# A change to a kernel

A Trainium2 kernel in Tile for eight cores. Each change is traced through the code before it is run; then its result is given, and at the end why.

## The inputs

From the reference program:

~~~python
D_MODEL = 1024
BATCH = 1
SEQ = 512
DEPTH = 1
HEAD_DIM = 64
N_FOX_HEADS = 8
N_DIL_HEADS = 8
FOX_WIDTH = N_FOX_HEADS * HEAD_DIM
DIL_WIDTH = N_DIL_HEADS * HEAD_DIM
MIX_WIDTH = FOX_WIDTH + DIL_WIDTH
IN_WIDTH = 3 * FOX_WIDTH + N_FOX_HEADS + 3 * DIL_WIDTH
DILATION_PATTERNS = ((128, 1), (512, 4), (2048, 16))
Q_BLOCK = 128
RMS_EPS = 1e-6
NEG_INF = -1e30
PEER_HEADS = 8
PEER_NKEYS = 128
PEER_EXPERTS = PEER_NKEYS * PEER_NKEYS
PEER_TOPK = 16
PEER_QDIM = 256
PEER_HALF = PEER_QDIM // 2
PEER_CHUNK = 128
kernel_name = "hybrid_fox_dilated_peer_block"
_drawn_inputs = setup_float32
def setup_float32(seed: int = 0) -> dict:
    key = jax.random.key(0)
    ks = jax.random.split(key, 14)
    f32 = jnp.float32
    sd = D_MODEL ** -0.5
    x = jax.random.normal(ks[0], (BATCH, SEQ, D_MODEL), f32)
    norm1_g = 1.0 + 0.05 * jax.random.normal(ks[1], (DEPTH, D_MODEL), f32)
    w_in = jnp.concatenate([
        sd * jax.random.normal(ks[2], (DEPTH, D_MODEL, 3 * FOX_WIDTH), f32),
        0.1 * sd * jax.random.normal(ks[3], (DEPTH, D_MODEL, N_FOX_HEADS), f32),
        sd * jax.random.normal(ks[4], (DEPTH, D_MODEL, 3 * DIL_WIDTH), f32),
    ], axis=-1)
    b_forget = 3.0 + 0.1 * jax.random.normal(ks[5], (DEPTH, N_FOX_HEADS), f32)
    w_out = MIX_WIDTH ** -0.5 * jax.random.normal(ks[6], (DEPTH, MIX_WIDTH, D_MODEL), f32)
    norm2_g = 1.0 + 0.05 * jax.random.normal(ks[7], (DEPTH, D_MODEL), f32)
    peer_wq = sd * jax.random.normal(ks[8], (DEPTH, D_MODEL, PEER_HEADS * PEER_QDIM), f32)
    peer_subkeys = PEER_HALF ** -0.5 * jax.random.normal(ks[9], (DEPTH, PEER_HEADS, 2, PEER_NKEYS, PEER_HALF), f32)
    peer_u = sd * jax.random.normal(ks[10], (DEPTH, PEER_EXPERTS, D_MODEL), f32)
    peer_v = (PEER_HEADS ** -0.5) * jax.random.normal(ks[11], (DEPTH, PEER_EXPERTS, D_MODEL), f32)
    normf_g = 1.0 + 0.05 * jax.random.normal(ks[12], (D_MODEL,), f32)
    return {"x": x, "norm1_g": norm1_g, "w_in": w_in, "b_forget": b_forget, "w_out": w_out,
            "norm2_g": norm2_g, "peer_wq": peer_wq, "peer_subkeys": peer_subkeys,
            "peer_u": peer_u, "peer_v": peer_v, "normf_g": normf_g}
def setup_float32(seed=0):
    import zlib
    import numpy as np
    out = dict(_drawn_inputs(seed))
    spreads = {}
    factors = {'b_forget': 23.76}
    for name, (base, spread) in spreads.items():
        noise = np.random.default_rng([zlib.crc32(name.encode()), seed]).standard_normal(out[name].shape)
        drawn = base * np.exp(spread * noise) if base else spread * noise
        out[name] = __import__('jax').numpy.asarray(drawn.astype(out[name].dtype))
    for name, factor in factors.items():
        out[name] = (out[name] * factor).astype(out[name].dtype)
    return out
def setup_inputs():
    return {k: jnp.asarray(v).astype(jnp.bfloat16) for k, v in setup_float32(0).items()}
~~~

## The kernel

This version passes the check below. Parts that the changes do not touch are left out, as marked.

~~~python
import contextlib
import numpy as np
import ml_dtypes
from concourse import bass, mybir
F32 = mybir.dt.float32
BF = mybir.dt.bfloat16
U32 = mybir.dt.uint32
ALU = mybir.AluOpType
ACTF = mybir.ActivationFunctionType
AX = mybir.AxisListType
GROUPS = [list(range(8))]
ALL = ("core_a", "core_b", "hbm")
EPS = 1e-6
BIG = 1e30
def input_shard_spec():
    return {
        "b_forget": (None, ALL),
        "peer_wq": (None, None, ALL),
        "peer_subkeys": (None, ALL, None, None, None),
        "peer_u": (None, ALL, None),
        "peer_v": (None, ALL, None),
    }
def _dil_tables():
    dist = 384 + np.arange(128)[:, None] - np.arange(512)[None, :]
    mult = ((dist <= 128).astype(np.int32) + (dist % 4 == 0) + (dist % 16 == 0)) * (dist >= 0)
    out = np.empty((8, 128, 512), np.float32)
    for h in range(8):
        bias = np.log(np.maximum(mult, 1)) - 2.0 ** (-(h + 1)) * dist
        out[h] = -np.where(mult > 0, bias, -BIG)
    return out.reshape(8 * 128, 512)
def kernel(tc, ins, outs):
# ... lines 32 to 36 left out
    iot8 = np.tile(np.repeat(np.arange(128), 8), (128, 1))
    sel32 = (np.arange(128)[:, None] % 32 == np.arange(128)[None, :] % 32)
# ... lines 39 to 41 left out
    cf = np.tile(np.arange(128), (128, 2)).astype(np.uint32).view(np.float32)
# ... lines 43 to 52 left out
    with tc.sbuf_pool(name="const", bufs=1) as cp, tc.sbuf_pool(name="big", bufs=1) as bp, \
# ... lines 54 to 57 left out
        xs = [ov.tile([128, 2, 1024], BF, name=f"x_sb{h}", offset=32768 + 4096 * h) for h in range(2)]
        cbf_sb = cp.tile([128, 512], BF, name="cbf_sb")
        def load_x(t):
            nc.sync.dma_start(out=xs[t // 2][:, t % 2, :], in_=x[128 * t:128 * (t + 1), :])
# ... lines 62 to 66 left out
        grows = cp.tile([8, 128], BF, name="grows")
        nc.gpsimd.dma_start(out=grows[0:8, :], in_=ins["norm1_g"][0].rearrange("(o p) -> o p", p=128))
        g2row = cp.tile([1, 1024], BF, name="g2row")
        nc.gpsimd.dma_start(out=g2row[:], in_=ins["norm2_g"][0:1, :])
        g2p = cp.tile([1, 1024], BF, name="g2p")
# ... lines 72 to 74 left out
        bfor_b = cp.tile([128, 1], BF, name="bfor_b")
        nc.gpsimd.dma_start(out=bfor_b[:], in_=ins["b_forget"][0:1, :].broadcast_to([128, 1]))
        bfor = cp.tile([128, 1], F32, name="bfor")
        nc.gpsimd.tensor_copy(bfor[:], bfor_b[:])
        sel32 = cp.tile([128, 128], F32, name="sel32")
        nc.gpsimd.tensor_copy(sel32[:], cbf_sb[:, 384:512])
        w_sb = ov.tile([128, 8, 385], BF, name="w_sb", offset=57344)
        def load_w(i, c0, n):
            nc.sync.dma_start(out=w_sb[:, :, i:i + n],
                              in_=w_in[:, bass.ds(sp * n + c0, n)].rearrange("(o p) c -> p o c", p=128))
# ... lines 85 to 91 left out
        dil_sb = cp.tile([128, 512], F32, name="dil_sb")
        nc.sync.dma_start(out=dil_sb[:], in_=c_dil[bass.ds(sp * 128, 128), :])
        wo_sb = ov.tile([128, 8, 1024], BF, name="wo_sb", offset=98304)
        nc.sync.dma_start(out=wo_sb[0:64], in_=w_out[0:512, :].rearrange("(r p) d -> p r d", p=64))
        nc.sync.dma_start(out=wo_sb[64:128], in_=w_out[512:1024, :].rearrange("(r p) d -> p r d", p=64))
        xos = [bp.tile([32, 1024], BF, name=f"xo_sb{h}") for h in range(2)]
# ... lines 98 to 100 left out
        u_sb = [ov.tile([128, 16, 256], BF, name=f"u_sb{b}", offset=8192 * b) for b in range(4)]
        wq_sb = bp.tile([128, 8, 256], BF, name="wq_sb")
        sk_sb = bp.tile([128, 2, 128], BF, name="sk_sb")
        cf_sb = cp.tile([128, 256], F32, name="cf_sb")
        iotau_sb = cf_sb[:].bitcast(U32).rearrange("p (a b) -> p a b", a=2)
        gfb = cp.tile([16, 1024], BF, name="gfb")
        iota_sb = cp.tile([128, 128, 8], BF, name="iota_sb")
        def load_u(lo, hi, hold=None):
            for b in range(lo, hi):
                if hold is not None:
                    nc.gpsimd.tensor_copy(u_sb[b // 2][0:1, 8 * (b % 2), 0:1], hold)
                for g in range(4):
                    nc.sync.dma_start(out=u_sb[b // 2][32 * g:32 * g + 32, 8 * (b % 2):8 * (b % 2) + 8, :],
                                      in_=u_loc[256 * b:256 * (b + 1), 256 * g:256 * g + 256].rearrange(
                                          "(e j) w -> j e w", j=32))
        epsc = cp.tile([128, 1], F32, name="epsc")
        nc.vector.memset(epsc[:], EPS)
        warm = cp.tile([128, 512], BF, name="warm")
        nc.vector.memset(warm[:], 0.0)
        def warm_up(n, after=None):
            wps = psa.tile([128, 512], F32, name="wps", tag="psa")
            for _ in range(n):
                with (tc.issue_after(after.ins) if after is not None else contextlib.nullcontext()):
                    last = nc.tensor.matmul(wps[:], lhsT=warm[:, 0:128], rhs=warm[:], start=True, stop=True)
            return last
        warm_up(9)
        def pin(after):
            return tc.issue_after(after.ins) if after is not None else contextlib.nullcontext()
        def rms_rstd(dst, ssq, n):
            nc.scalar.activation(dst, ssq, ACTF.Ln, bias=epsc[0:n, :], scale=1.0 / 1024)
            nc.scalar.activation(dst, dst, ACTF.Exp, scale=-0.5)
        def norm1(h):
            xn = ov.tile([128, 2, 1024], BF, name=f"xn{h}", offset=40960 + 4096 * h)
            tps = [(psb if h and d else psa).tile([128, 4, 2, 128], BF, name="tp", tag="psb" if h and d else "psa")
                   for d in range(2)]
            for tl in range(2):
                xt = xs[h][:, tl, :]
                junk = ov.tile([128, 1024], BF, name="junk", offset=65536 + 2048 * (2 * h + tl))
                ss = cp.tile([128, 2], F32, name=f"ss{h}{tl}")
                rstd = cp.tile([128, 1], F32, name=f"rstd{h}{tl}")
# ... lines 141 to 150 left out
        def evac_g(dst, ps, d, act):
            if act:
                return nc.scalar.activation(dst, ps, ACTF.Copy, scale=gT[:, d:d + 1])
            else:
                return nc.vector.tensor_scalar(out=dst, in0=ps, scalar1=gT[:, d:d + 1], scalar2=None, op0=ALU.mult)
        xnTs = [ov.tile([128, 8, 256], BF, name=f"xnT{h}", offset=49152 + 4096 * h) for h in range(2)]
        def evac1(h, tps):
            for d in range(8):
                evac_g(xnTs[h][:, d, :], tps[d // 4][:, d % 4].rearrange("p t c -> p (t c)"), d, d // 4)
        qTs = [bp.tile([128, 256], BF, name=f"qT{h}") for h in range(2)]
        kTs = [bp.tile([128, 256], BF, name=f"kT{h}") for h in range(2)]
        def proj_qk(h, i, dst, after=None):
            ps = psb.tile([128, 256], F32, name="ps_qk", tag="psb")
            with pin(after):
                for d in range(8):
                    nc.tensor.matmul(ps[:], lhsT=w_sb[:, d, 128 * i:128 * i + 128], rhs=xnTs[h][:, d, :],
                                     start=(d == 0), stop=(d == 7))
            if h == 1:
                nc.scalar.activation(dst[:], ps[:], ACTF.Copy, scale=-0.125 if i == 0 else 1.0)
            elif i == 0:
                nc.vector.tensor_scalar(out=dst[:], in0=ps[:], scalar1=-0.125, scalar2=None, op0=ALU.mult)
            else:
                nc.vector.tensor_copy(dst[:], ps[:])
        cb = cp.tile([128, 512], F32, name="cb")
        def forget(h, after=None):
            z_ps = (psa if h else psu).tile([128, 256], F32, name="z_ps", tag="psa" if h else "psu")
# ... lines 177 to 179 left out
            az = wp.tile([128, 256], F32, name="az", bufs=1)
            zm = wp.tile([128, 256], F32, name="zm", bufs=1)
# ... lines 182 to 190 left out
        vaug = bp.tile([128, 4, 2, 65], BF, name="vaug")
        nc.gpsimd.memset(vaug[:, :, :, 64:65], 1.0)
        def proj_v(ts, pool, tag, copy, after=None):
            n = len(ts)
            v_ps = pool.tile([128, n, 128], F32, name="v_ps", tag=tag)
            with pin(after):
                for k, t in enumerate(ts):
                    for d in range(8):
                        last = nc.tensor.matmul(v_ps[:, k, :], lhsT=xnTs[t // 2][:, d, 128 * (t % 2):128 * (t % 2) + 128],
                                                rhs=w_sb[:, d, 256:384], start=(d == 0), stop=(d == 7))
            copy(vaug[:, ts[0]:ts[0] + n, :, 0:64], v_ps[:].rearrange("p t (a b) -> p t a b", a=2))
            return last
        def scores(qb, hd, after=None):
            W = 128 * (qb + 1)
            pr = slice(64 * hd, 64 * hd + 64)
            s_ps = psa.tile([128, 512], F32, name="s_ps", tag="psa")
# ... lines 207 to 216 left out
        os_ = [bp.tile([128, 2, 128], BF, name=f"o_sb{h}") for h in range(2)]
        lastexp = [None]
        lastred = [None]
        def att_p(qb, hd, s_ps, after=None, afterv=None):
            W = 128 * (qb + 1)
            s_sb = wp.tile([128, 512], F32, name="s_sb", bufs=3)
            nm = wp.tile([128, 1], F32, name="nm", bufs=4)
            bias = cb[:, 0:W] if hd == 0 else dil_sb[:, 512 - W:512]
            with pin(afterv):
                lastred[0] = nc.vector.tensor_tensor_reduce(out=s_sb[:, 0:W], in0=s_ps[:, 0:W], in1=bias, scale=1.0, scalar=3e38,
                                               op0=ALU.add, op1=ALU.min, accum_out=nm[:])
            p_sb = wp.tile([128, 512], BF, name="p_sb", bufs=4)
            with pin(after):
                lastexp[0] = nc.scalar.activation(p_sb[:, 0:W], s_sb[:, 0:W], ACTF.Exp, bias=nm[:], scale=-1.0)
            return p_sb
        def att_t(qb, p_sb, after=None, afterc=None):
            W = 128 * (qb + 1)
            pt_ps = pst.tile([128, 512], BF, name="pt_ps", tag="pst")
            with pin(after):
                for kb in range(qb + 1):
                    last = nc.tensor.transpose(pt_ps[:, 128 * kb:128 * kb + 128], p_sb[:, 128 * kb:128 * kb + 128],
                                               ident)
            pT = wp.tile([128, 512], BF, name="pT", bufs=3)
            with pin(afterc):
                nc.vector.tensor_copy(pT[:, 0:W], pt_ps[:, 0:W])
            return pT, last
        def att_o(qb, hd, pT, o_ps, after=None):
            with pin(after):
                for kb in range(qb + 1):
                    last = nc.tensor.matmul(o_ps[:, qb % 2, hd, :], lhsT=pT[:, 128 * kb:128 * kb + 128],
                                            rhs=vaug[:, kb, hd, :], start=(kb == 0), stop=(kb == qb))
            return last
        def att_z(h, o_ps, after=None):
            rz = wp.tile([128, 2, 2, 1], F32, name="rz", bufs=2)
            with pin(after):
                nc.vector.reciprocal(rz[:], o_ps[:, :, :, 64:65])
            return nc.vector.tensor_tensor(out=os_[h][:].rearrange("p t (a b) -> p t a b", a=2), in0=o_ps[:, :, :, 0:64],
                                    in1=rz[:].broadcast_to([128, 2, 2, 64]), op=ALU.mult)
        mxs = [ov.tile([16, 8, 2, 128], BF, name=f"mx{h}", offset=40960 + 4096 * h) for h in range(2)]
        xgs = [ov.tile([128, 2, 1024], BF, name=f"xg{h}", offset=49152 + 4096 * h) for h in range(2)]
        hs = [bp.tile([128, 256], F32, name=f"h_sb{h}") for h in range(2)]
        xn2s = [bp.tile([32, 1024], BF, name=f"xn2{h}") for h in range(2)]
        def e1(h):
            mx = mxs[h]
            with tc.collective(replica_groups=GROUPS, shared_outs=[mx[:]], sems=1, stream=f"e1{h}") as cc:
                inc = cc.remote_dma_broadcast_einops(mx[:], os_[h][:], remote_sem=cc.sems[0],
                                                     rearrange="R (S p) t h -> S p R t h")
                cc.wait_inc(cc.sems[0], inc, acquire=[mx[:]])
        lastmt = [None]
        def mix_t(h, after=None):
            mt_ps = pst.tile([128, 8, 2, 16], BF, name="mt_ps", tag="pst")
            with pin(after):
                for r in range(8):
                    for t in range(2):
                        last = nc.tensor.transpose(mt_ps[:, r, t, :], mxs[h][:, r, t, :], ident[0:16, 0:16])
            mT = bp.tile([128, 8, 32], BF, name=f"mT{h}")
            lastmt[0] = (nc.scalar.copy if h else nc.vector.tensor_copy)(mT[:], mt_ps[:].rearrange("p r t q -> p r (t q)"))
            return mT, last
        def out_proj(h, mT, after=None):
            hp = [psb.tile([128, 256], F32, name="h_ps", tag="psb") for n in range(2)]
            with pin(after):
                for c in range(4):
                    nc.tensor.matmul(hp[c // 2][32 * c:32 * c + 32, :], lhsT=ident[0:32, 0:32],
                                     rhs=xos[h][:, 256 * c:256 * c + 256], start=True, stop=False)
                for r in range(8):
                    for c in range(4):
                        lastp = nc.tensor.matmul(hp[c // 2][32 * c:32 * c + 32, :], lhsT=mT[:, r, :],
                                                 rhs=wo_sb[:, r, 256 * c:256 * c + 256], start=False, stop=(r == 7))
            return hp, lastp
        def norm2(h, hp, lastp, later=None, afterv=None):
            junk2 = wp.tile([128, 256], BF, name="junk2", bufs=1)
            sq = cp.tile([128, 1], F32, name=f"sq{h}")
# ... lines 289 to 291 left out
            sq_ps = pst.tile([128, 1], F32, name="sq_ps", tag="pst")
            if later:
                lastp = later(lastp)
            with tc.issue_after(lastp.ins):
                lastp = nc.tensor.matmul(sq_ps[:], lhsT=sel32[:], rhs=sq[:], start=True, stop=True)
            rstd2 = cp.tile([128, 1], F32, name=f"rstd2{h}")
            rms_rstd(rstd2[:], sq_ps[:], 128)
            for c in range(4):
# ... lines 300 to 302 left out
                if c > 1:
                    aft1 = nc.scalar.activation(dst, src, ACTF.Copy, scale=rstd2[pr, :])
                else:
                    with pin(afterv):
                        aft0 = nc.vector.tensor_scalar(out=dst, in0=src, scalar1=rstd2[pr, :],
                                                       scalar2=None, op0=ALU.mult)
            return lastp, aft0, aft1
        lasth = [None]
        def keep_h(h, hp, aft):
            with tc.issue_after(aft.ins):
                nc.scalar.copy(hs[h][0:64, :], hp[0][0:64, :])
                lasth[0] = nc.scalar.copy(hs[h][64:128, :], hp[1][64:128, :])
        def e2(h):
            xg = xgs[h]
            with tc.collective(replica_groups=GROUPS, shared_outs=[xg[:]], sems=1, stream=f"e2{h}") as cc:
                inc = cc.remote_dma_broadcast_einops(xg[:], xn2s[h][:], remote_sem=cc.sems[0],
                                                     repeat="R (t p) d -> S (R p) t d", sizes={"t": 2})
                cc.wait_inc(cc.sems[0], inc, acquire=[xg[:]])
        xTs = [bp.tile([128, 8, 256], BF, name=f"xT{h}") for h in range(2)]
        lastev = [None, None]
        def tok_t(h, after=None):
            with pin(after):
                for dd in range(4):
                    pool, tag = (psb, "psb") if (dd > 1) != (h == 1) else (psa, "psa")
                    tp = pool.tile([128, 2, 2, 128], BF, name="tp", tag=tag)
                    for e in range(2):
                        d = 2 * dd + e
                        for t in range(2):
                            last = nc.tensor.transpose(tp[:, e, t, :], xgs[h][:, t, 128 * d:128 * d + 128], ident)
                    for e in range(2):
                        d = 2 * dd + e
                        lastev[dd % 2] = evac_g(xTs[h][:, d, :], tp[:, e].rearrange("p t c -> p (t c)"), d + 8, dd % 2)
            return last
        uT = ov.tile([128, 16, 4, 128, 2], BF, name="uT", offset=65536)
        def u_block(i, after=None):
            with pin(after):
                src = u_sb[i // 4][:, 4 * (i % 4):4 * (i % 4) + 4, :].rearrange("p e w -> p (e w)").bitcast(U32)
                dst = uT[:, i].rearrange("p c e b -> p (c e b)").bitcast(U32)
                last = nc.vector.transpose(out=dst.rearrange("p (c e k) -> p e c k", c=4, e=4),
                                    in_=src.rearrange("p (e c k) -> p e c k", e=4, c=4))
            return last
        tps = norm1(0)
        tps1 = norm1(1)
        gps = pst.tile([128, 8], BF, name="gps", tag="pst")
        nc.tensor.transpose(gps[:], grows[:], ident[0:8, 0:8])
        gT = cp.tile([128, 16], F32, name="gT")
        nc.vector.tensor_copy(gT[:, 0:8], gps[:])
# ... lines 350 to 355 left out
        forget(0)
        proj_v([0, 1], psb, "psb", nc.vector.tensor_copy)
        o_a = psu.tile([128, 2, 2, 65], F32, name="o_ps", tag="psu")
        for hd in (1, 0):
            pt_ps = pst.tile([128, 3, 128], BF, name="pt_ps", tag="pst")
            pT = wp.tile([128, 512], BF, name="pT", bufs=3)
            for k in range(2):
                s_ps = sa[k] if hd else scores(1 - k, 0)[0]
                p_sb = att_p(1 - k, hd, s_ps)
                for kb in range(2 - k):
                    lastpt = nc.tensor.transpose(pt_ps[:, 2 * k + kb, :], p_sb[:, 128 * kb:128 * kb + 128], ident)
            nc.vector.tensor_copy(pT[:, 0:384], pt_ps[:].rearrange("p a b -> p (a b)"))
            att_o(1, hd, pT[:, 0:256], o_a)
# ... lines 369 to 372 left out
        sA, last = scores(3, 1)
        sB, last = scores(2, 1, last)
# ... lines 375 to 377 left out
        for g in range(4):
            nc.sync.dma_start(out=wq_sb[32 * g:32 * g + 32].rearrange("j (c b) k -> j c (b k)", b=2),
                              in_=wq_loc[256 * g:256 * g + 256, :].rearrange("(c j b) k -> j c (b k)", c=4, b=2))
        load_u(1, 2, os_[0][0:1, 0, 0:1])
        o_b = psu.tile([128, 2, 2, 65], F32, name="o_ps", tag="psu")
        mT, last = mix_t(0, last)
        pA = att_p(3, 1, sA, None, lastmt[0])
        pB = att_p(2, 1, sB)
        last = proj_v([2], psa, "psa", nc.scalar.copy, last)
        hp, last = out_proj(0, mT, last)
        last = proj_v([3], psa, "psa", nc.scalar.copy, last)
        sC, last = scores(3, 0, last)
        ha = norm2(0, hp, last)
        gps2 = pst.tile([128, 8], F32, name="gps2", tag="pst")
        last = ha[0]
        for d in range(8):
            with pin(last):
                last = nc.tensor.matmul(gps2[:, d:d + 1], lhsT=g2p[:, 128 * d:128 * d + 128], rhs=ident[0:1, 0:1],
                                        start=True, stop=True)
        nc.scalar.copy(gT[:, 8:16], gps2[:])
        sD, last = scores(2, 0, last)
        pC = att_p(3, 0, sC, ha[2])
        pD = att_p(2, 0, sD)
        keep_h(0, hp, lastexp[0])
        tA, last = att_t(3, pA, last)
        tB, last = att_t(2, pB, last)
        last = warm_up(2, last)
        tC, last = att_t(3, pC, last)
        last = att_o(3, 1, tA, o_b, last)
        last = att_o(2, 1, tB, o_b, last)
        tD, last = att_t(2, pD, last)
        last = att_o(3, 0, tC, o_b, last)
        last = lasta = att_o(2, 0, tD, o_b, last)
        e2(0)
        nc.gpsimd.tensor_copy(sk_sb[0:1, 0, 0:1], xn2s[0][0:1, 1023:1024])
        nc.sync.dma_start(out=sk_sb[:], in_=sk_loc.rearrange("h k d -> k h d"))
        nc.gpsimd.tensor_copy(cf_sb[0:1, 0:1], xn2s[0][0:1, 1023:1024])
        nc.sync.dma_start(out=cf_sb[:], in_=c_f[:, :])
        load_u(2, 3, xn2s[0][0:1, 1023:1024])
        v_sb = [ov.tile([128, 4, 1024], BF, name=f"v_sb{b}", offset=8192 * b) for b in range(4)]
        def load_v(b):
            nc.gpsimd.tensor_copy(v_sb[b][0:1, 0, 0:1], xTs[1][0:1, 0, 0:1] if b < 2 else rts[1][0:1, 1, 47:48])
            nc.sync.dma_start(out=v_sb[b][:], in_=v_loc[512 * b:512 * (b + 1), :].rearrange("(i p) d -> p i d", p=128))
        rects = [(0, 1, 16), (1, 1, 8), (2, 2, 5), (4, 4, 3), (8, 8, 1)]
        NC_ = sum(n * b for _, n, b in rects)
        rrs = []
        rts = []
        def route_q(half, q2, p, after=None, ds=range(8), ps=None):
            pool, tag = (pst, "pst") if p else (psu, "psu") if half else (psa, "psa")
            if ps is None:
                ps = pool.tile([128, 256], F32, name="ps_q2", tag=tag)
            with pin(after):
                for d in ds:
                    last = nc.tensor.matmul(ps[:], lhsT=wq_sb[:, d, 128 * p:128 * p + 128], rhs=xTs[half][:, d, :],
                                            start=(d == 0), stop=(d == 7))
            if 7 not in ds:
                return last, ps
            nc.scalar.copy(q2[:, p, :], ps[:])
            return last
        def route_s(half, q2, after):
            s_ps = pst.tile([128, 2, 2, 128], F32, name="sc_ps", tag="pst")
            with pin(after):
                for t in range(2):
                    for p in range(2):
                        last = nc.tensor.matmul(s_ps[:, t, p, :], lhsT=q2[:, p, 128 * t:128 * t + 128],
                                                rhs=skT[:, p, :], start=True, stop=True)
            return s_ps, last
        def route(half, s_ps, after=None, aftere=None, afterx=None, fill=None):
            vals = bp.tile([128, 2, 2, 16], F32, name="vals", bufs=2)
            for t in range(2):
                pk = wp.tile([128, 2, 128], F32, name="pk")
# ... lines 449 to 452 left out
                for p in range(2):
                    with pin(afterx if t and p else None):
                        nc.vector.max(out=vals[:, t, p, 0:8], in_=pk[:, p, :])
                    pk2 = wp.tile([128, 128], F32, name="pk2")
# ... lines 457 to 459 left out
            idx = bp.tile([128, 2, 2, 16], U32, name="idx", bufs=2)
# ... lines 461 to 469 left out
            dv = bp.tile([128, 2, 2, 16], F32, name="dv", bufs=2)
            nc.vector.tensor_tensor(out=dv[:], in0=vals[:], in1=vals[:, :, :, 0:1].broadcast_to([128, 2, 2, 16]),
                                    op=ALU.subtract)
            nc.vector.tensor_scalar(out=dv[:, :, 0, :], in0=dv[:, :, 0, :], scalar1=-0.015625, scalar2=None,
                                    op0=ALU.add)
            cd = bp.tile([128, 2, NC_], F32, name="cd", bufs=2)
            ci = bp.tile([128, 2, NC_], U32, name="ci", bufs=2)
            o = 0
            for a0, n, b in rects:
                src_a = dv[:, :, 0, a0:a0 + n].unsqueeze(3).broadcast_to([128, 2, n, b])
                src_b = dv[:, :, 1, 0:b].unsqueeze(2).broadcast_to([128, 2, n, b])
                ia = idx[:, :, 0, a0:a0 + n].unsqueeze(3).broadcast_to([128, 2, n, b])
                ib = idx[:, :, 1, 0:b].unsqueeze(2).broadcast_to([128, 2, n, b])
                dsti = slice(o, o + n * b)
                nc.vector.tensor_tensor(out=cd[:, :, dsti].rearrange("p t (a b) -> p t a b", a=n), in0=src_a,
# ... lines 485 to 490 left out
            top = bp.tile([128, 2, 16], F32, name="top", bufs=2)
# ... lines 492 to 494 left out
            for t in range(2):
                with pin(after):
                    nc.vector.max(out=top[:, t, 0:8], in_=cd[:, t, :])
                cd2 = wp.tile([128, NC_], F32, name="cd2")
# ... lines 499 to 501 left out
            ge = bp.tile([128, 2, 16], F32, name="ge", bufs=2)
            gz = bp.tile([128, 2], F32, name="gz", bufs=2)
            with pin(aftere):
                lastg = nc.scalar.activation(ge[:], top[:], ACTF.Exp)
            ids = bp.tile([128, 2, 2, 16], U32, name="ids", bufs=2)
            nc.vector.tensor_scalar(out=ids[:, 0], in0=top[:].bitcast(U32), scalar1=7, scalar2=127,
# ... lines 508 to 510 left out
            rt = bp.tile([128, 2, 48], BF, name="rt", bufs=2)
            nc.vector.tensor_copy(rt[:, :, 0:32].rearrange("p t (j k) -> p j t k", j=2), ids[:])
            rts.append(rt)
            if half == 0:
                route_z(0, ge, gz, rt)
            else:
                later.append(lambda: route_z(1, ge, gz, rt))
            return lastg, lastt
        later = []
        def route_z(half, ge, gz, rt):
            nc.vector.tensor_reduce(out=gz[:], in_=ge[:], axis=AX.X, op=ALU.add)
            nc.vector.reciprocal(gz[:], gz[:])
            nc.vector.tensor_tensor(out=rt[:, :, 32:48], in0=ge[:], in1=gz[:].unsqueeze(2).broadcast_to([128, 2, 16]),
                                    op=ALU.mult)
            rr = bp.tile([16, 8, 2, 48], BF, name="rr", bufs=2)
            with tc.collective(replica_groups=GROUPS, shared_outs=[rr[:]], sems=1, stream=f"e3{half}") as cc:
                inc = cc.remote_dma_broadcast_einops(rr[:], rt[:], remote_sem=cc.sems[0],
                                                     rearrange="R (S q) t f -> S q R t f")
                cc.wait_inc(cc.sems[0], inc, acquire=[rr[:]])
            rrs.append(rr)
        aTs = [ov.tile([128, 16, 256], BF, name=f"aT{h}", offset=32768 + 8192 * h) for h in range(2)]
        def hid_mm(h, i, after=None):
            pool, tag = (psb, "psb") if (h, i) == (0, 6) else (psa, "psa")
            ps = pool.tile([128, 2, 256], F32, name="hid_ps", tag=tag)
            with pin(after):
                for e in range(2):
                    for d in range(8):
                        last = nc.tensor.matmul(ps[:, e, :], lhsT=uT[:, i + e, d // 2, :, d % 2], rhs=xTs[h][:, d, :],
                                                start=(d == 0), stop=(d == 7))
            return ps, last
        def hid_g(h, i, ps, after=None):
            with pin(after):
                return nc.scalar.activation(aTs[h][:, i:i + 2, :], ps[:], ACTF.Gelu)
        def hid(h, i, after=None, afterg=None):
            ps, last = hid_mm(h, i, after)
            return last, hid_g(h, i, ps, afterg)
        grs = []
        ros = []
        def gates_ro(half, after):
            rr = rrs[half]
            ro_ps = pst.tile([128, 3, 2, 16], BF, name="ro_ps", tag="pst")
            rc = bp.tile([16, 2, 3, 8, 16], BF, name="rc", bufs=2)
            with pin(after):
                for t in range(2):
                    nc.gpsimd.tensor_copy(rc[:, t].rearrange("q j r k -> q r j k"),
                                          rr[:, :, t, :].rearrange("q r (j k) -> q r j k", j=3))
                    for j in range(3):
                        last = nc.tensor.transpose(ro_ps[:, j, t, :], rc[:, t, j].rearrange("q r k -> q (r k)"),
                                                   ident[0:16, 0:16])
            ro = bp.tile([128, 3, 32], BF, name="ro", bufs=2)
            nc.scalar.copy(ro[:], ro_ps[:].rearrange("p j t q -> p j (t q)"))
            ros.append(ro)
            return last
        def gates(half, after=None, mid=None):
            ro = ros[half]
            lastv = []
            gT_sb = ov.tile([128, 8, 16, 32], BF, name="gT_sb", offset=49152 + 8192 * half)
            for q in range(4):
                oh = wp.tile([128, 2, 128, 8], BF, name="oh", bufs=3)
                def bc(j):
                    return ro[:, j, 8 * q:8 * q + 8].unsqueeze(1).broadcast_to([128, 128, 8])
                with pin(after):
                    nc.vector.tensor_tensor(out=oh[:, 0], in0=iota_sb[:], in1=bc(0), op=ALU.is_equal)
                    nc.vector.tensor_tensor(out=oh[:, 1], in0=iota_sb[:], in1=bc(1), op=ALU.is_equal)
                lastv.append(nc.vector.tensor_tensor(out=oh[:, 1], in0=oh[:, 1], in1=bc(2), op=ALU.mult))
                if mid and q == 1:
                    mid()
                for g in range(2):
                    g_ps = psb.tile([128, 4, 128], F32, name="g_ps", tag="psb")
                    for tt in range(4):
                        t = 4 * g + tt
                        nc.tensor.matmul(g_ps[:, tt, :], lhsT=oh[:, 1, :, t], rhs=oh[:, 0, :, t],
                                         start=True, stop=True)
                    t0 = 8 * q + 4 * g
                    nc.any.tensor_copy(gT_sb[:, :, :, t0:t0 + 4].rearrange("p s i t -> p t (s i)"), g_ps[:])
            gr = ov.tile([128, 8, 16, 32], BF, name="gr", offset=98304 + 8192 * half)
            with tc.collective(replica_groups=GROUPS, shared_outs=[gr[:]], sems=1, stream=f"e4{half}") as cc:
                inc = cc.remote_dma_broadcast_einops(gr[:], gT_sb[:], remote_sem=cc.sems[0],
                                                     rearrange="R p S i t -> S p R i t")
                cc.wait_inc(cc.sems[0], inc, acquire=[gr[:]])
            grs.append(gr)
            return lastv
        zb = att_z(1, o_b)
        e1(1)
        load_u(3, 6, os_[1][0:1, 0, 0:1])
        last = tok_t(0, lasta)
        ul = lastev[0]
        for i in range(2):
            ul = u_block(i, ul)
        skT = bp.tile([128, 2, 128], BF, name="skT")
        skp = pst.tile([128, 2, 128], BF, name="skp", tag="pst")
        for p in range(2):
            with pin(last):
                last = nc.tensor.transpose(skp[:, p, :], sk_sb[:, p, :], ident)
        with pin(ul):
            ul = nc.vector.tensor_copy(skT[:], skp[:])
        for i in range(2, 6):
            ul = u_block(i, ul)
        q2a = bp.tile([128, 2, 256], BF, name="q2", bufs=2)
        last = route_q(0, q2a, 0, last)
        mT, last = mix_t(1, last)
        last, q2p = route_q(0, q2a, 1, last, range(4))
        hp, last = out_proj(1, mT, last)
        h0 = []
        def fill0(after):
            after = route_q(0, q2a, 1, after, range(4, 8), q2p)
            return after
        hb = norm2(1, hp, last, fill0, ul)
        keep_h(1, hp, hb[2])
        e2(1)
        nc.gpsimd.tensor_copy(iota_sb[0:1, 0, 0:1], xn2s[1][0:1, 1023:1024])
        nc.sync.dma_start(out=iota_sb[:], in_=c_iota[:, :].rearrange("p (c t) -> p c t", t=8))
        nc.sync.dma_start(out=gfb[:], in_=ins["normf_g"][:].unsqueeze(0).broadcast_to([16, 1024]))
        load_u(6, 8, xn2s[1][0:1, 1023:1024])
        sc, last = route_s(0, q2a, hb[0])
        h0, last = hid_mm(0, 0, last)
        h1, last = hid_mm(0, 2, last)
        last = tok_t(1, last)
        gl = hid_g(0, 0, h0, lasth[0])
        gl = hid_g(0, 2, h1, gl)
        q2b = bp.tile([128, 2, 256], BF, name="q2", bufs=2)
        last = route_q(1, q2b, 0, last)
        last = route_q(1, q2b, 1, last)
        last, gl = hid(0, 4, last, gl)
        gea, rtt = route(0, sc, ul, gl, lastev[0], (6, 8))
        sc, last = route_s(1, q2b, last)
        ul = rtt
        for i in range(10, 16):
            ul = u_block(i, ul)
        for k in range(3, 8):
            last, gl = hid(0, 2 * k, last, gea)
            if k == 7:
                last = gates_ro(0, last)
        last, gl = hid(1, 0, last, gl)
        gea, rtt = route(1, sc, ul, gl)
        gates(0, rtt, later[0])
        for b in range(4):
            load_v(b)
        for k in range(1, 8):
            h, lastg = hid(1, 2 * k, last, gea)
            last = h
            if k == 3:
                last = gates_ro(1, h)
                lastv = gates(1)
        h16 = ov.tile([16, 4, 1024], F32, name="h16", offset=49152)
        for t in range(4):
            for c in range(4):
                p0 = 32 * c + 16 * (t % 2)
                nc.sync.dma_start(out=h16[:, t, 256 * c:256 * c + 256], in_=hs[t // 2][p0:p0 + 16, :])
        for half in range(2):
            with pin(lastv[1 + 2 * half]):
                for i in range(16):
                    a = aTs[half][:, i, :].rearrange("p (t s q) -> p t s q", t=2, s=8)
                    nc.vector.tensor_tensor(out=a, in0=a,
                                            in1=grs[half][:, :, i, :].rearrange("p s (t q) -> p t s q", t=2),
                                            op=ALU.mult)
        with tc.issue_after(lastg.ins):
            nc.scalar.preload_act_table_set("natural_log_exp_and_others")
        cuts = [[0, 512, 1024]] * 3 + [[0, 512, 896, 1024]]
        pes = [ov.tile([128, 1024], BF, name=f"pe_sb{t}", offset=65536 + 8192 * t) for t in range(4)]
        rss = [ov.tile([128, 1024], BF, name=f"rs{t}", offset=67584 + 8192 * t) for t in range(4)]
        hfs = [ov.tile([16, 1024], F32, name=f"hf{t}", offset=98304 + 8192 * (t % 2)) for t in range(4)]
        hgs = [ov.tile([16, 1024], F32, name=f"hg{t}", offset=102400 + 8192 * (t % 2)) for t in range(4)]
        ssfs = [cp.tile([16, 3], F32, name=f"ssf{t}") for t in range(4)]
        def expert_out(t, n, after=None):
            cs = slice(cuts[t][n], cuts[t][n + 1])
            w = cs.stop - cs.start
            ps = psa.tile([128, 512], F32, name="pe_ps", tag="psa")
            with pin(after):
                for i in range(16):
                    last = nc.tensor.matmul(ps[:, 0:w], lhsT=aTs[t // 2][:, i, 128 * (t % 2):128 * (t % 2) + 128],
                                            rhs=v_sb[i // 4][:, i % 4, cs], start=(i == 0), stop=(i == 15))
            nc.scalar.copy(pes[t][:, cs], ps[:, 0:w])
            with tc.collective(replica_groups=GROUPS, shared_outs=[rss[t][:, cs]], sems=1, stream=f"e5{t}{n}") as cc:
                inc = cc.remote_dma_broadcast_einops(rss[t][:, cs], pes[t][:, cs], remote_sem=cc.sems[0],
                                                     rearrange="R (S p) d -> S (R p) d")
                cc.wait_inc(cc.sems[0], inc, acquire=[rss[t][:, cs]])
            return last
        def residual(t, n, after):
            cs = slice(cuts[t][n], cuts[t][n + 1])
            w = cs.stop - cs.start
            pool, tag = (pst, "pst") if n == 1 else (psu, "psu")
            rd = pool.tile([128, 512], F32, name="rd_ps", tag=tag)
            with pin(after):
                last = nc.tensor.matmul(rd[0:16, 0:w], lhsT=sel32[0:16, 0:16], rhs=h16[:, t, cs], start=True, stop=False)
            return rd, last
        bsums = [cp.tile([16, 1], F32, name=f"bsum{t}") for t in range(4)]
        def mean_in(t):
            if len(cuts[t]) == 4:
                nc.vector.tensor_tensor(out=ssfs[t][:, 0:1], in0=ssfs[t][:, 0:1], in1=ssfs[t][:, 1:2], op=ALU.add)
            return nc.vector.tensor_scalar(out=bsums[t][:], in0=ssfs[t][:, 0:1], scalar1=1.0 / 1024, scalar2=EPS,
                                           op0=ALU.mult, op1=ALU.add)
        def reduce_in(t, n, after, rd=None):
            cs = slice(cuts[t][n], cuts[t][n + 1])
            w = cs.stop - cs.start
            jf = wp.tile([16, 512], BF, name="jf")
            if rd is not None:
                with pin(after):
                    last = nc.tensor.matmul(rd[0:16, 0:w], lhsT=sel_sb[:, 0:16], rhs=rss[t][:, cs], start=False,
                                            stop=True)
                nc.scalar.activation(jf[:, 0:w], rd[0:16, 0:w], ACTF.Square, accum_out=ssfs[t][:, n:n + 1])
                if n == 1:
                    after = mean_in(t)
                with (pin(after) if n == 1 else contextlib.nullcontext()):
                    nc.vector.tensor_tensor(out=hgs[t][:, cs], in0=rd[0:16, 0:w], in1=gfb[:, cs], op=ALU.mult)
                return last
            rd = psb.tile([128, 512], F32, name="rd_ps", tag="psb")
            q = w // 4
            with pin(after):
                for c in range(4):
                    last = nc.tensor.matmul(rd[32 * c:32 * c + 32, 0:q], lhsT=sel_sb[:, 0:32],
                                            rhs=rss[t][:, cs.start + q * c:cs.start + q * c + q], start=True, stop=True)
            for c in range(4):
                cc_ = slice(cs.start + q * c, cs.start + q * c + q)
                nc.vector.tensor_tensor(out=hfs[t][:, cc_], in0=rd[32 * c:32 * c + 16, 0:q], in1=h16[:, t, cc_],
                                        op=ALU.add)
            nc.scalar.activation(jf[:, 0:w], hfs[t][:, cs], ACTF.Square, accum_out=ssfs[t][:, n:n + 1])
            nc.vector.tensor_tensor(out=hgs[t][:, cs], in0=hfs[t][:, cs], in1=gfb[:, cs], op=ALU.mult)
            return last
        def finish_tile(t):
            rf = wp.tile([16, 1], F32, name="rf")
            n = len(cuts[t]) - 2
            if n == 1:
                mean_in(t)
# ... lines 735 to 737 left out
            of = ov.tile([16, 1024], BF, name="of", offset=69632 + 8192 * t)
            nc.vector.tensor_scalar(out=of[:, 0:640], in0=hgs[t][:, 0:640], scalar1=rf[:], scalar2=None, op0=ALU.mult)
            nc.scalar.activation(of[:, 640:1024], hgs[t][:, 640:1024], ACTF.Copy, scale=rf[:])
            og = ov.tile([128, 1024], BF, name="og", offset=71680 + 8192 * t)
            with tc.collective(replica_groups=GROUPS, shared_outs=[og[:]], sems=1, stream=f"e6{t}") as cc:
                inc = cc.remote_dma_broadcast_einops(og[:], of[:], remote_sem=cc.sems[0],
                                                     repeat="R p d -> S (R p) d")
                cc.wait_inc(cc.sems[0], inc, acquire=[og[:]])
            nc.sync.dma_start(out=out[0, 128 * t:128 * t + 128, :], in_=og[:])
        for t in range(4):
            last = expert_out(t, 0)
            if t:
                last = reduce_in(t - 1, 0, last)
                last = reduce_in(t - 1, 1, last)
                finish_tile(t - 1)
            last = expert_out(t, 1)
        last = reduce_in(3, 0, last)
        last = expert_out(3, 2, last)
        rd2, last = residual(3, 2, last)
        rd1, last = residual(3, 1, last)
        last = reduce_in(3, 1, last, rd1)
# ... lines 759 to 761 left out
~~~

## The check

Each version is built for the chip and then run in the instruction-level simulator with its race detector on. The run must end, and the outputs must be finite and agree with the reference within bounds. A version can fail by a data race, a semaphore race, a deadlock, NaN or inf, wrong values, a read of memory that it has not written, or a refusal by the build. The simulator fills memory that was never written with NaN and refuses most reads of bytes that still belong to an earlier tile. Tile gives a tile its slot at its first write; tiles of one tag take their slots in the order in which the code first writes them, while other ready work may be reordered; a deadlock over slots is found when the kernel is built.

## Change 1, to the kernel above

~~~diff
--- before.py
+++ after.py
@@ -561,35 +561,45 @@
             nc.scalar.copy(ro[:], ro_ps[:].rearrange("p j t q -> p j (t q)"))
             ros.append(ro)
             return last
-        def gates(half, after=None, mid=None):
+        gTs = []
+        def gates_oh(half, q, after=None):
             ro = ros[half]
-            lastv = []
-            gT_sb = ov.tile([128, 8, 16, 32], BF, name="gT_sb", offset=49152 + 8192 * half)
-            for q in range(4):
-                oh = wp.tile([128, 2, 128, 8], BF, name="oh", bufs=3)
-                def bc(j):
-                    return ro[:, j, 8 * q:8 * q + 8].unsqueeze(1).broadcast_to([128, 128, 8])
+            oh = wp.tile([128, 2, 128, 8], BF, name="oh", bufs=3)
+            def bc(j):
+                return ro[:, j, 8 * q:8 * q + 8].unsqueeze(1).broadcast_to([128, 128, 8])
+            with pin(after):
+                nc.vector.tensor_tensor(out=oh[:, 0], in0=iota_sb[:], in1=bc(0), op=ALU.is_equal)
+                nc.vector.tensor_tensor(out=oh[:, 1], in0=iota_sb[:], in1=bc(1), op=ALU.is_equal)
+            return oh, nc.vector.tensor_tensor(out=oh[:, 1], in0=oh[:, 1], in1=bc(2), op=ALU.mult)
+        def gates_mm(half, q, oh, after=None):
+            if q == 0:
+                gTs.append(ov.tile([128, 8, 16, 32], BF, name=f"gT_sb{half}", offset=49152 + 8192 * half))
+            for g in range(2):
+                g_ps = psb.tile([128, 4, 128], F32, name="g_ps", tag="psb")
                 with pin(after):
-                    nc.vector.tensor_tensor(out=oh[:, 0], in0=iota_sb[:], in1=bc(0), op=ALU.is_equal)
-                    nc.vector.tensor_tensor(out=oh[:, 1], in0=iota_sb[:], in1=bc(1), op=ALU.is_equal)
-                lastv.append(nc.vector.tensor_tensor(out=oh[:, 1], in0=oh[:, 1], in1=bc(2), op=ALU.mult))
-                if mid and q == 1:
-                    mid()
-                for g in range(2):
-                    g_ps = psb.tile([128, 4, 128], F32, name="g_ps", tag="psb")
                     for tt in range(4):
                         t = 4 * g + tt
-                        nc.tensor.matmul(g_ps[:, tt, :], lhsT=oh[:, 1, :, t], rhs=oh[:, 0, :, t],
-                                         start=True, stop=True)
-                    t0 = 8 * q + 4 * g
-                    nc.any.tensor_copy(gT_sb[:, :, :, t0:t0 + 4].rearrange("p s i t -> p t (s i)"), g_ps[:])
-            gr = ov.tile([128, 8, 16, 32], BF, name="gr", offset=98304 + 8192 * half)
+                        after = nc.tensor.matmul(g_ps[:, tt, :], lhsT=oh[:, 1, :, t], rhs=oh[:, 0, :, t],
+                                                 start=True, stop=True)
+                t0 = 8 * q + 4 * g
+                nc.scalar.copy(gTs[half][:, :, :, t0:t0 + 4].rearrange("p s i t -> p t (s i)"), g_ps[:])
+            return after
+        def e4(half):
+            if half == 0:
+                grs.extend(ov.tile([128, 8, 16, 32], BF, name=f"gr{h}", offset=98304 + 8192 * h) for h in range(2))
+            gr = grs[half]
             with tc.collective(replica_groups=GROUPS, shared_outs=[gr[:]], sems=1, stream=f"e4{half}") as cc:
-                inc = cc.remote_dma_broadcast_einops(gr[:], gT_sb[:], remote_sem=cc.sems[0],
+                inc = cc.remote_dma_broadcast_einops(gr[:], gTs[half][:], remote_sem=cc.sems[0],
                                                      rearrange="R p S i t -> S p R i t")
                 cc.wait_inc(cc.sems[0], inc, acquire=[gr[:]])
-            grs.append(gr)
-            return lastv
+            return gr
+        def weigh(half, gr, after):
+            with pin(after):
+                for i in range(16):
+                    a = aTs[half][:, i, :].rearrange("p (t s q) -> p t s q", t=2, s=8)
+                    last = nc.vector.tensor_tensor(out=a, in0=a, in1=gr[:, :, i, :].rearrange("p s (t q) -> p t s q", t=2),
+                                                   op=ALU.mult)
+            return last
         zb = att_z(1, o_b)
         e1(1)
         load_u(3, 6, os_[1][0:1, 0, 0:1])
@@ -643,34 +653,45 @@
                 last = gates_ro(0, last)
         last, gl = hid(1, 0, last, gl)
         gea, rtt = route(1, sc, ul, gl)
-        gates(0, rtt, later[0])
         for b in range(4):
             load_v(b)
-        for k in range(1, 8):
-            h, lastg = hid(1, 2 * k, last, gea)
-            last = h
-            if k == 3:
-                last = gates_ro(1, h)
-                lastv = gates(1)
-        h16 = ov.tile([16, 4, 1024], F32, name="h16", offset=49152)
-        for t in range(4):
-            for c in range(4):
-                p0 = 32 * c + 16 * (t % 2)
-                nc.sync.dma_start(out=h16[:, t, 256 * c:256 * c + 256], in_=hs[t // 2][p0:p0 + 16, :])
-        for half in range(2):
-            with pin(lastv[1 + 2 * half]):
-                for i in range(16):
-                    a = aTs[half][:, i, :].rearrange("p (t s q) -> p t s q", t=2, s=8)
-                    nc.vector.tensor_tensor(out=a, in0=a,
-                                            in1=grs[half][:, :, i, :].rearrange("p s (t q) -> p t s q", t=2),
-                                            op=ALU.mult)
+        oh0, vl = gates_oh(0, 0, rtt)
+        oh1, vl = gates_oh(0, 1, vl)
+        later[0]()
+        last = hid(1, 2, last, gea)[0]
+        last = gates_mm(0, 0, oh0, last)
+        oh0, vl = gates_oh(0, 2, vl)
+        last = hid(1, 4, last, gea)[0]
+        last = gates_mm(0, 1, oh1, last)
+        oh1, vl = gates_oh(0, 3, vl)
+        last = hid(1, 6, last, gea)[0]
+        last = gates_mm(0, 2, oh0, last)
+        last = gates_ro(1, last)
+        oh0, vl = gates_oh(1, 0, vl)
+        last = hid(1, 8, last, gea)[0]
+        last = gates_mm(0, 3, oh1, last)
+        gr0 = e4(0)
+        oh1, vl = gates_oh(1, 1, vl)
+        last = hid(1, 10, last, gea)[0]
+        last = hid(1, 12, last, gea)[0]
+        last = gates_mm(1, 0, oh0, last)
+        last, lastg = hid(1, 14, last, gea)
+        last = gates_mm(1, 1, oh1, last)
+        vl = weigh(0, gr0, vl)
+        h16s = []
+        def load_h16(h):
+            h16s.append(ov.tile([16, 2, 1024], F32, name=f"h16{h}", offset=49152 + 8192 * h))
+            for t in range(2):
+                for c in range(4):
+                    p0 = 32 * c + 16 * t
+                    nc.sync.dma_start(out=h16s[h][:, t, 256 * c:256 * c + 256], in_=hs[h][p0:p0 + 16, :])
+        load_h16(0)
         with tc.issue_after(lastg.ins):
             nc.scalar.preload_act_table_set("natural_log_exp_and_others")
         cuts = [[0, 512, 1024]] * 3 + [[0, 512, 896, 1024]]
         pes = [ov.tile([128, 1024], BF, name=f"pe_sb{t}", offset=65536 + 8192 * t) for t in range(4)]
         rss = [ov.tile([128, 1024], BF, name=f"rs{t}", offset=67584 + 8192 * t) for t in range(4)]
-        hfs = [ov.tile([16, 1024], F32, name=f"hf{t}", offset=98304 + 8192 * (t % 2)) for t in range(4)]
-        hgs = [ov.tile([16, 1024], F32, name=f"hg{t}", offset=102400 + 8192 * (t % 2)) for t in range(4)]
+        hfs, hgs = [], []
         ssfs = [cp.tile([16, 3], F32, name=f"ssf{t}") for t in range(4)]
         def expert_out(t, n, after=None):
             cs = slice(cuts[t][n], cuts[t][n + 1])
@@ -692,7 +713,7 @@
             pool, tag = (pst, "pst") if n == 1 else (psu, "psu")
             rd = pool.tile([128, 512], F32, name="rd_ps", tag=tag)
             with pin(after):
-                last = nc.tensor.matmul(rd[0:16, 0:w], lhsT=sel32[0:16, 0:16], rhs=h16[:, t, cs], start=True, stop=False)
+                last = nc.tensor.matmul(rd[0:16, 0:w], lhsT=sel32[0:16, 0:16], rhs=h16s[t // 2][:, t % 2, cs], start=True, stop=False)
             return rd, last
         bsums = [cp.tile([16, 1], F32, name=f"bsum{t}") for t in range(4)]
         def mean_in(t):
@@ -722,7 +743,7 @@
                                             rhs=rss[t][:, cs.start + q * c:cs.start + q * c + q], start=True, stop=True)
             for c in range(4):
                 cc_ = slice(cs.start + q * c, cs.start + q * c + q)
-                nc.vector.tensor_tensor(out=hfs[t][:, cc_], in0=rd[32 * c:32 * c + 16, 0:q], in1=h16[:, t, cc_],
+                nc.vector.tensor_tensor(out=hfs[t][:, cc_], in0=rd[32 * c:32 * c + 16, 0:q], in1=h16s[t // 2][:, t % 2, cc_],
                                         op=ALU.add)
             nc.scalar.activation(jf[:, 0:w], hfs[t][:, cs], ACTF.Square, accum_out=ssfs[t][:, n:n + 1])
             nc.vector.tensor_tensor(out=hgs[t][:, cs], in0=hfs[t][:, cs], in1=gfb[:, cs], op=ALU.mult)
@@ -745,7 +766,19 @@
                 cc.wait_inc(cc.sems[0], inc, acquire=[og[:]])
             nc.sync.dma_start(out=out[0, 128 * t:128 * t + 128, :], in_=og[:])
         for t in range(4):
-            last = expert_out(t, 0)
+            last = expert_out(t, 0, last if t == 0 else None)
+            if t == 0:
+                oh0, vl = gates_oh(1, 2, vl)
+                oh1, vl = gates_oh(1, 3, vl)
+                last = gates_mm(1, 2, oh0, last)
+                last = gates_mm(1, 3, oh1, last)
+                weigh(1, e4(1), vl)
+                load_h16(1)
+                last = expert_out(t, 1, last)
+                for k in range(4):
+                    hfs.append(ov.tile([16, 1024], F32, name=f"hf{k}", offset=98304 + 8192 * (k % 2)))
+                    hgs.append(ov.tile([16, 1024], F32, name=f"hg{k}", offset=102400 + 8192 * (k % 2)))
+                continue
             if t:
                 last = reduce_in(t - 1, 0, last)
                 last = reduce_in(t - 1, 1, last)
~~~

### Trace

1. Hunks in order.
 - `gates` is split into `gates_oh` (three Vector operations into `oh`, tag `oh`, 3 slots), `gates_mm` (eight matmuls into two `g_ps` tiles of tag `psb`, then `nc.scalar.copy` into `gTs[half]`) and `e4` (the collective into `grs[half]`); the separate loop of multiplies becomes `weigh` (sixteen multiplies in place on `aTs[half]`).
 - The call `gates(0, rtt, later[0])` goes. The `load_v` loop stays, and after it comes a hand-interleaved sequence with `later[0]()` inside it. `h16` becomes two tiles `h16s[h]`.
 - `hfs` and `hgs` become empty lists, filled later.
 - `residual` and `reduce_in` index `h16s[t // 2][:, t % 2, cs]`.
 - The final loop at t = 0 does the remaining half-1 gates, `weigh(1, ...)`, `load_h16(1)` and `expert_out(0, 1)`, and then `continue`.

2. `oh` slots. The first writes come in the order (0,0), (0,1), (0,2), (0,3), (1,0), (1,1), (1,2), (1,3), on slots 0,1,2,0,1,2,0,1.
 - (0,3) needs (0,0) released; its reader `gates_mm(0, 0, oh0, last)` is written earlier.
 - (1,0) needs `gates_mm(0, 1, ...)`, also earlier.
 - The last, (1,3), needs `gates_mm(1, 0, ...)`, which stands before `hid(1, 14, ...)`.
 - The Python names `oh0` and `oh1` are rebound only after the matmul call that used them. No slot waits on a later instruction.

3. Does the TensorE chain wait on Vector work that waits on TensorE?
 - `gates_mm(0, 0)` needs `oh` (0,0), which needs `ros[0]` from `gates_ro(0, last)` at k == 7. That is earlier in the chain.
 - `gates_ro(1, last)` needs `rrs[1]`, which `route_z(1)` appends through `later[0]()`. That call stands before `hid(1, 2, ...)`, so the list entry exists.
 - `expert_out(0, 0, last)` reads `aTs[0]` after `weigh(0, gr0, vl)`, which needs `gr0`. Its inputs are `gates_mm(0, 0..3)`, all earlier in the TensorE chain.
 - `gates_oh(1, 2, vl)` is pinned behind `weigh(0)`, and its matmuls come after `expert_out(0, 0)`. The chain runs forward only.

4. Overlay bytes.
 - `gT_sb0` is 8·16·32·2 = 8192 bytes at 49152..57344, and `gT_sb1` is at 57344..65536.
 - `h16s[0]` is 2·1024·4 = 8192 bytes at 49152, so it covers only `gT_sb0`. `h16s[1]` covers only `gT_sb1`.
 - `load_h16(0)` follows `e4(0)`, and `load_h16(1)` follows `e4(1)`, so each comes after the last reader of the bytes it takes.
 - `gr0` and `gr1` lie at 98304..106496 and 106496..114688. `hf0`/`hg0` cover `gr0`, and `hf1`/`hg1` cover `gr1`. Both pairs are made after `weigh(1, e4(1), vl)`, so the older readers are recorded first.

5. Lists at their first use. `hfs` and `hgs` have four entries by the end of t = 0. The first reader is `reduce_in(0, 0, ...)` at t = 1. `h16s` has both entries by then, with index `t // 2` up to 1 and `t % 2` up to 1. The t = 0 trip calls `expert_out(0, 1, last)` itself before `continue`, so no tile is skipped or repeated. At t = 3 the call `expert_out(3, 1)` and the tail are unchanged.

6. Operand rules. `nc.scalar.copy` reads fp32 PSUM and writes bf16 SBUF, which ScalarE may do. Each `g_ps` is 4·128·4 = 2048 bytes, one bank, with each matmul starting and stopping its own columns. The Trainium skill's PSUM page says that `first_mm` clears bits and not data, so four single-matmul groups in one bank do not disturb one another.

7. The moved call leaves `load_v` in a different place relative to `later[0]()`. What does `load_v` read? Its line is `nc.gpsimd.tensor_copy(v_sb[b][0:1, 0, 0:1], xTs[1][0:1, 0, 0:1] if b < 2 else rts[1][0:1, 1, 47:48])`.
 - For b = 0 and b = 1 the source is `xTs[1]`, written by `tok_t(1, last)` well before.
 - For b = 2 and b = 3 the source is `rts[1]`, partition 0, t = 1, column 47.

8. Who writes column 47 of `rts[1]`?
 - `route` makes `rt = bp.tile([128, 2, 48], BF, name="rt", bufs=2)` and writes `rt[:, :, 0:32]` by `tensor_copy`. It then appends the tile to `rts`. Nothing is left out between these lines.
 - Columns 32 to 47 come only from `route_z`, by `out=rt[:, :, 32:48]`.
 - For half 0 `route` calls `route_z(0, ...)` at once. For half 1 it stores it: `later.append(lambda: route_z(1, ge, gz, rt))`.

9. Order before the change: `gates(0, rtt, later[0])` ran `mid()` at q == 1, so `route_z(1)` was traced before the `load_v` loop. The copies for b = 2 and 3 thus depended on a finished write.
 Order after it: `route(1, sc, ul, gl)`, then `for b in range(4): load_v(b)`, then `gates_oh(0, 0, rtt)`, `gates_oh(0, 1, vl)`, and only then `later[0]()`. The copies at b = 2 and 3 are now traced before the only write of that column.

10. Could dependency tracking still put the write first? Dependencies follow the order of tracing. A read traced first and a write traced second make the write wait for the read. The read therefore comes first on every schedule.

11. Could the bytes hold something older? `rt` has two slots and two tiles, so half 1 takes a slot that half 0 did not use. Slot 1 holds only columns 0..31 of each t. The element at t = 1, column 47 is in the unwritten part of the row, which the simulator fills with NaN. An older tile's bytes beneath that slot would not make it a written element of this tile either.

12. Would the value matter if the read were tolerated? The element goes to `v_sb[b][0:1, 0, 0:1]`, and the DMA that follows overwrites all of `v_sb[b]`. The NaN would not reach an output. The fault is thus the unwritten read itself, a timing hold whose source is not there yet. Wrong outputs do not follow from it.

13. Weighing. Slots, overlays, lists and engine order close on the printed lines. The bodies of `finish_tile`, `route` and `tok_t` are partly left out, but the `rt` lines are all printed. The certain fault is the copy in `load_v(2)` from `rts[1][0:1, 1, 47:48]` ahead of `route_z(1)`. The forecast is a failure by a read of memory never written, with a report of NaN on the way as the lesser possibility.

Verdict before the run: it reads memory that it has not written, or goes out of bounds (chance of passing: 4 in 100).

### Result

The version read memory that it had not written, or went out of bounds.

~~~text
concourse.bass_interp.WorkerFailure: Worker process crashed during simulation: 1 (exit code 1), 2 (exit code 1), 3 (exit code 1), 4 (exit code 1), 5 (exit code 1), 6 (exit code 1), 7 (exit code 1), 8 (exit code 1)
Worker 1 raised RuntimeError: Attempt to read data for sbuf tensor rt_1199 (id: 158) accessed memory that's uninitialized
(The other workers' errors are in this exception's `raised`, and on stderr.)
~~~

## Trying a fix

Step 9 found it: the uninitialized `rt_1199` is `rts[1]`, whose column 47 `load_v(2)` and `load_v(3)` read before `later[0]()` writes it. Moving the `load_v` loop behind that call restores the old order and leaves the change's Vector interleaving alone.

~~~diff
--- before.py
+++ after.py
@@ -654,9 +654,9 @@
         last, gl = hid(1, 0, last, gl)
         gea, rtt = route(1, sc, ul, gl)
-        for b in range(4):
-            load_v(b)
         oh0, vl = gates_oh(0, 0, rtt)
         oh1, vl = gates_oh(0, 1, vl)
         later[0]()
+        for b in range(4):
+            load_v(b)
         last = hid(1, 2, last, gea)[0]
         last = gates_mm(0, 0, oh0, last)
~~~

With the loop behind `later[0]()`, the two copies depend on the multiply into `rt[:, :, 32:48]`. The `v_sb` tiles are still first written after every `u_block`, and no tile or byte is added. The build had already accepted the slots. What remains is a fault that the early stop hid, in the second half's gates, `h16s` or the `hfs` overlays; steps 4 and 5 speak against one there. Chance of passing: 88 in 100.

The patched version passed the check.

The run confirms that the unwritten read is gone and that the check finds no second fault behind it; the patched version was not run on a chip. The patch cures the fault. It gives up the early place of all four loads, though only the copies for b = 2 and 3 read `rts[1]`. Calling `later[0]()` just ahead of the loop is another place to mend; no run tested it.

## Why change 1 failed

Tile takes dependencies in the order in which the code is traced, so a deferred write that is traced late cannot feed a read traced before it. Before the change, `mid()` inside `gates(0, rtt, later[0])` put that write ahead of the `load_v` loop.

On a chip the copied element would be stale, but the DMA into `v_sb[b][:]` overwrites it, and Tile orders that DMA after the copy. The output would be unharmed; what is lost is the hold on the load's timing. Only the checker objects (not run on a chip).

The trace in hindsight. The forecast was right. Steps 8 to 10 decided it. The result settles step 11's doubt in favour of unwritten bytes, and step 13's lesser possibility of a NaN report did not occur. Two statements are false, and neither bears on the forecast. Step 4 says that `h16s[0]` "covers only `gT_sb0`" and that "`h16s[1]` covers only `gT_sb1`"; the range 49152..57344 had also held `xnT0` and `xnT1`, then `xg0` and `xg1` (4096 bytes each at 49152 and 53248), and `w_sb` had lain in the range 57344..65536. The readers of those tiles are traced before the `gT_sb` tiles take the bytes, so the order that step 4 states holds. Step 13 counts `tok_t` among the bodies that are partly left out; it is printed whole.

To carry over. When a deferred call, or a reader of what it writes, changes place, list every part of a tile that the call writes and check that each reader that needs the write, including a dummy copy that only holds back a DMA, is still traced after it.
